# A change to a kernel

A Trainium2 kernel in Tile. Each change is traced through the code before it is run; then its result is given, and at the end why.

## The inputs

From the reference program:

~~~python
D_MODEL = 1024
BATCH = 1
SEQ = 1024
DEPTH = 2
GRID_W = 64
CTX_LEN = 256
HEAD_DIM = 64
ATTN_HEADS = 8
ATTN_KV_HEADS = 2
ATTN_GROUP = ATTN_HEADS // ATTN_KV_HEADS
ATTN_WIDTH = ATTN_HEADS * HEAD_DIM
KV_WIDTH = ATTN_KV_HEADS * HEAD_DIM
ATTN_SCALE = HEAD_DIM ** -0.5
Q_BLOCK = 128
ROPE_THETA = 10000.0
HYENA_WIDTH = 256
HYENA_ORDER = 2
SHORT_CONV = 3
FILTER_BANDS = 16
FILTER_EMB = 1 + 2 * FILTER_BANDS
FILTER_HIDDEN = 64
HYENA_TARGET = 1e-2
HYENA_FAST_DECAY_PCT = 0.3
HYENA_SLOW_DECAY_PCT = 1.5
HYENA_MIN_DECAY = math.log(HYENA_TARGET) / HYENA_SLOW_DECAY_PCT
HYENA_MAX_DECAY = math.log(HYENA_TARGET) / HYENA_FAST_DECAY_PCT
GLA_HEADS = 4
GLA_DK = 32
GLA_DV = 64
GLA_K_WIDTH = GLA_HEADS * GLA_DK
GLA_V_WIDTH = GLA_HEADS * GLA_DV
GLA_GATE_RANK = 16
GLA_GATE_TAU = 16.0
GLA_CHUNK = 64
MIX_WIDTH = ATTN_WIDTH + HYENA_WIDTH + GLA_V_WIDTH
FFN_HIDDEN = -(-8 * D_MODEL // (3 * 256)) * 256
N_MOD = 6
NORM_EPS = 1e-6
IN_WIDTH = sum(IN_SPLITS)
~~~

The reference program's inputs, by name, type and shape:

~~~text
x: float32 [1, 1024, 1024]
c: float32 [1, 1024]
ctx: float32 [1, 256, 1024]
c_ctx: float32 [1024]
ada_w: float32 [2, 1024, 6144]
ada_b: float32 [2, 6144]
norm1_g: float32 [2, 1024]
w_in: float32 [2, 1024, 2336]
q_norm_g: float32 [2, 64]
k_norm_g: float32 [2, 64]
hy_conv_w: float32 [2, 3, 768]
hy_conv_b: float32 [2, 768]
filt_w1: float32 [2, 33, 64]
filt_b1: float32 [2, 64]
filt_w2: float32 [2, 64, 64]
filt_b2: float32 [2, 64]
filt_w3: float32 [2, 64, 1024]
filt_freq: float32 [2, 64]
hy_bias: float32 [2, 2, 256]
gla_gate_w: float32 [2, 2, 16, 128]
gla_gate_b: float32 [2, 2, 128]
out_norm_g: float32 [2, 1024]
w_out: float32 [2, 1024, 1024]
norm2_g: float32 [2, 1024]
ffn_w1: float32 [2, 1024, 2816]
ffn_w3: float32 [2, 1024, 2816]
ffn_w2: float32 [2, 2816, 1024]
final_norm_g: float32 [1024]
~~~

## The kernel

This version passes the check below. Parts that the changes do not touch are left out, as marked.

~~~python
import math
from contextlib import ExitStack
import numpy as np
import concourse.bass as bass
import concourse.tile as tile
from concourse import mybir
F32 = mybir.dt.float32
F32R = mybir.dt.float32r
BF16 = mybir.dt.bfloat16
U32 = mybir.dt.uint32
AF = mybir.ActivationFunctionType
ALU = mybir.AluOpType
AX = mybir.AxisListType
P = 128
D = 1024
KC = D // P
NLAT, NCTX = 1024, 256
NTOK = NLAT + NCTX
BLK = [(0, 512), (512, 512), (1024, 256)]
DEPTH = 2
HID = 2816
NHC = HID // P
EPS = 1e-6
TWO_PI = 2.0 * math.pi
MAGIC = 1.5 * 2.0 ** 23
C_Q, C_K, C_V, C_HY, C_GQ, C_GK, C_GV, C_GR, C_GF = 0, 512, 640, 768, 1536, 1664, 1792, 2048, 2304
R_ADAB, R_N1, R_N2, R_CW, R_CB, R_HB, R_GB, R_ON, R_END = 0, 48, 56, 64, 82, 88, 92, 94, 102
def _round12(a):
    b = np.asarray(a, np.float32).view(np.uint32).astype(np.uint64)
    b = (b + 0x7FF + ((b >> 12) & 1)) & ~np.uint64(0xFFF)
    return b.astype(np.uint32).view(np.float32)
def _hilo(m):
    m = np.asarray(m, np.float64)
    hi = _round12(m.astype(np.float32))
    lo = _round12((m - hi).astype(np.float32))
    return hi, lo
def _pk(m):
    t, k = m.shape
    return np.stack([x.reshape(t // P, P, k).transpose(1, 0, 2).reshape(P, -1) for x in _hilo(m)])
# ... lines 40 to 55 left out
    def half(L):
        k, s = np.arange(L // 2), np.arange(L // 2)
        return np.cos(np.pi * (2 * k[None] + 1) * (2 * s[:, None] + 1) / (2 * L))
# ... lines 59 to 88 left out
OFF = {}
# ... lines 90 to 93 left out
DFT_W = _o
HYB = {1024: 6, 512: 4, 256: 8, "my": 6, "spec": 3, "t": 2}
class Builder:
    def __init__(self, tc, A, out, dbg=None):
        self.tc, self.nc, self.A, self.out = tc, tc.nc, A, out
        self.dbg = dbg or {}
        self.uid = 0
        self.epoch, self.sines = None, []
    def nm(self, s):
        self.uid += 1
        return f"{s}_{self.uid}"
    def dump(self, name, ap):
        if name in self.dbg:
            self.nc.sync.dma_start(out=self.dbg[name], in_=ap)
    def pool(self, name, bufs=1, **kw):
        return self.tc.tile_pool(name=self.nm(name), bufs=bufs, **kw)
    def t(self, pool, shape, dt, tag, bufs=None):
        kw = {} if bufs is None else {"bufs": bufs}
        return pool.tile(shape, dt, name=self.nm(tag), tag=tag, **kw)
    def ps(self, role=None):
        role = self.role if role is None else role
        if role is None:
            role = self.cyc[self.nps % len(self.cyc)]
            self.nps += 1
        banks = self.banks[role]
        self.turn[role] = (self.turn[role] + 1) % len(banks)
        return self.psum.tile([P, 512], F32, name=self.nm("ps"), tag=f"ps{banks[self.turn[role]]}", bufs=1)
    def roles(self, *banks):
        self.banks, self.turn = banks, [-1] * len(banks)
    def act_table(self, name):
        if self.epoch is not None:
            self.epoch.__exit__(None, None, None)
        ins = self.nc.scalar.preload_act_table_set(name)
        self.tc.keep_in_program_order(ins)
        for i in self.sines:
            self.tc.add_manual_dep(ins.ins, i.ins.name,
                                   mybir.DependencyInfo(mybir.DependencyClass.NoSync, mybir.DependencyReason.DATA), reason="sine")
        self.sines = []
        self.epoch = self.tc.issue_after(getattr(ins, "ins", ins))
        self.epoch.__enter__()
    def mm(self, out, w, x, start, stop):
        self.nc.tensor.matmul(out, w, x, start=start, stop=stop)
    def mm3(self, out, w, x, start, stop):
        self.mm(out, w[0], x[0], start, False)
        self.mm(out, w[0], x[1], False, False)
        self.mm(out, w[1], x[0], False, stop)
    def tr(self, out, in_, n=P):
        self.nc.tensor.transpose(out, in_, self.ident[:n, :n])
    def lo(self, eng, out, x, hi):
        eng.tensor_tensor(out=out, in0=x, in1=hi.bitcast(F32), op=ALU.subtract)
    def rsqrt(self, pool, v, n, tag, eps=None, bufs=2):
        nc = self.nc
        r = self.t(pool, [P, 512], F32, tag, bufs)[:, :n]
        w = self.t(pool, [P, 512], F32, tag, bufs)[:, :n]
        if eps is None:
# ... lines 149 to 151 left out
        nc.scalar.activation(r, r, AF.Exp, scale=-0.5)
# ... lines 153 to 156 left out
    def setup(self, es):
        nc, tc, A = self.nc, self.tc, self.A
        self.role, self.nps, self.cyc = None, 0, (0, 1, 2, 3)
        self.roles((0, 1), (2, 3), (4, 5), (6, 7))
        self.psum = es.enter_context(tc.tile_pool(name="psum", bufs=8, space=bass.MemoryType.PSUM))
        self.const = es.enter_context(tc.tile_pool(name="const", bufs=1, side="right"))
        self.dram = es.enter_context(tc.tile_pool(name="dram", bufs=1, space=bass.MemoryType.DRAM))
# ... lines 164 to 181 left out
        self.mod = [self.t(cp, [P, 48, 2], F32, f"mod{l}") for l in range(DEPTH)]
# ... lines 183 to 185 left out
        self.gk_d = self.t(d, [2, P, NTOK], F32, "gk_d")
        self.gv_d = self.t(d, [P, 10, 256], F32, "gv_d")
        self.gqk_d = self.t(d, [2, P, NTOK], F32, "gqk_d")
        self.gr_d = self.t(d, [2, P, NTOK], F32, "gr_d")
        self.v_d = self.t(d, [P, 10, P], F32, "v_d")
        self.qT_d = self.t(d, [4, P, NTOK], F32, "qT_d")
        self.kT_d = self.t(d, [P, NTOK], F32, "kT_d")
        self.y_d = self.t(d, [8, P, NTOK], F32, "y_d")
        self.h_d = self.t(d, [8, P, NTOK], F32, "h_d")
        self.sp_d = [self.t(d, [2, 2, P, 18, P], F32, f"sp_d{l}") for l in range(DEPTH)]
        self.spc_d = self.t(d, [2, 2, P, 6, P], F32, "spc_d")
        self.f2_d = self.t(d, [2, 64, NTOK], F32, "f2_d")
    def vectors(self, vp, silb, ahead):
        nc, A = self.nc, self.A
        for srcs in ((("c", None, 8), ("c_ctx", None, 8)),
                     (("filt_b1", None, 1), ("filt_b2", None, 1), ("filt_freq", None, 1),
                      ("hy_conv_w", R_CW, 18), ("hy_conv_b", R_CB, 6), ("hy_bias", R_HB, 4), ("gla_gate_b", R_GB, 2),
                      ("out_norm_g", R_ON, 8), ("final_norm_g", None, 8)),
                     (("ada_b", R_ADAB, 48), ("norm1_g", R_N1, 8), ("norm2_g", R_N2, 8))):
# ... lines 205 to 229 left out
    def ada_bias(self, l, part, c0, n):
        r = R_ADAB + part * 8 + c0 // P
        m = part * 8 + c0 // P
        return self.mod[l][:, m:m + n, :], self.vec[l][:, r:r + n].unsqueeze(2).to_broadcast([P, n, 2])
    def ada_raw(self, l, part, k, wp):
        raw = self.t(wp, [P, D], F32, "ada", 6)
        self.ada_last = self.nc.sync.dma_start(out=raw, in_=self.A["ada_w"][l, k * P:(k + 1) * P, part * D:(part + 1) * D])
        return raw
    def ada_pe(self, l, part, wp, silb, ahead=()):
        nc = self.nc
        ps = [self.ps(), self.ps()]
# ... lines 241 to 246 left out
        for i in range(2):
# ... lines 248 to 256 left out
            nc.vector.tensor_tensor(out=out, in0=sums, in1=bias, op=ALU.add)
    def ada_dve(self, l, part, half, wp):
        nc = self.nc
        acc = [self.t(wp, [P, 512], F32, "acc", 2) for w in range(2)]
# ... lines 261 to 270 left out
        def finish():
            ps = self.ps()
            for w in range(2):
                self.mm(ps[64 * w:64 * w + 64], self.ones[:, :64], acc[w], True, True)
            rows = self.t(wp, [P, 512], F32, "nacc", 1)[:65]
            nc.scalar.copy(rows, ps[:65])
            ps = self.ps()[:, :4 * 65].rearrange("p (m r) -> p m r", m=4)
            for m in range(4):
                self.tr(ps[:, m], rows[:, m * P:(m + 1) * P], 65)
            out, bias = self.ada_bias(l, part, c0, 4)
            nc.vector.tensor_tensor(out=out, in0=ps[:, :, 0:65:64], in1=bias, op=ALU.add)
        return finish
    def norm_scale(self, l, which):
        nc = self.nc
        sc = self.mod[l][:, (1 if which == 1 else 4) * 8:(1 if which == 1 else 4) * 8 + 8, :]
        g = self.vec[l][:, (R_N1 if which == 1 else R_N2):(R_N1 if which == 1 else R_N2) + 8]
        a = self.t(self.const, [P, 8, 2], F32, f"nsc{l}{which}")
        nc.vector.tensor_scalar(out=a, in0=sc, scalar1=-0.5, scalar2=-0.5, op0=ALU.mult, op1=ALU.add)
        nc.vector.tensor_tensor(out=a, in0=a, in1=g.unsqueeze(2).to_broadcast([P, 8, 2]), op=ALU.mult)
        return a
    def square(self, h, k, n, tp, acc):
        nc = self.nc
        if k == 0:
            acc = self.t(tp, [P, 512], F32, "nacc", 1)[:, :n]
            nc.scalar.activation(acc, h[:, k, :], AF.Square)
            return acc
        sq = self.t(tp, [P, 512], F32, "nsq", 2)[:, :n]
        nc.scalar.activation(sq, h[:, k, :], AF.Square)
        nc.vector.tensor_tensor(out=acc, in0=acc, in1=sq, op=ALU.add)
        if k < KC - 1:
            return acc
        m = n // P
        ps = self.ps(1)[:, :m]
        for j in range(m):
            self.mm(ps[:, j:j + 1], acc[:, j * P:(j + 1) * P], self.onesd[:, 0:1], True, True)
        return self.inv_rms(ps, m, tp)
    def inv_rms(self, ps, m, tp):
        nc = self.nc
        r = self.t(tp, [P, 4], F32, "nrs", 3)[:, :m]
        nc.vector.tensor_scalar(out=r, in0=ps, scalar1=EPS, scalar2=None, op0=ALU.add)
        nc.gpsimd.tensor_tensor(out=r, in0=r, in1=self.mh[:, :m], op=ALU.pow)
        return r
    def spread(self, r, n, tp):
        dg = self.t(tp, [P, 4, P], F32, "nsq", 2)[:, :n // P]
        for j in range(n // P):
            self.nc.vector.tensor_scalar(out=dg[:, j], in0=self.ident, scalar1=r[:, j:j + 1], scalar2=-2.0, op0=ALU.mult, op1=ALU.mult)
        ps = self.ps(1)[:, :n]
        self.mm(ps, self.ones, dg.rearrange("p j t -> p (j t)"), True, True)
        return ps
    def norm_u(self, h, u, scale, shift, r, tp, pool=(), tags=("s", "acc")):
        nc = self.nc
        n = h.shape[2]
        for k in range(KC):
# ... lines 324 to 329 left out
            else:
                nc.scalar.activation(hi, x, AF.Identity, bias=shift[:, k:k + 1])
                nc.vector.scalar_tensor_tensor(out=lo, in0=x, scalar=shift[:, k:k + 1], in1=hi.bitcast(F32),
                                               op0=ALU.add, op1=ALU.subtract)
    def load_w(self, src, n=P, wp=None, raws=None, lo_eng=None):
        nc = self.nc
        raw = self.t(raws or self.wp, [P, KC, P], F32, "raw", 1)
        nc.sync.dma_start(out=raw[:, :, :n], in_=src.rearrange("(k p) c -> p k c", p=P))
        if wp:
            hl = self.t(wp, [P, 2, KC, P], F32R, "hl", 1)
        else:
            self.nhl = 1 - self.nhl
            hl = self.hl[:, self.nhl * 2048:self.nhl * 2048 + 2048].rearrange("p (s k c) -> p s k c", s=2, k=KC)
        self.split(raw[:, :, :n], hl[:, 0, :, :n], hl[:, 1, :, :n], lo_eng)
        return hl
    def split(self, raw, hi, lo, lo_eng=None):
        self.nc.scalar.copy(hi, raw)
        self.lo(lo_eng or self.nc.gpsimd, lo, raw, hi)
    def load_h(self, hp, xp):
        nc, A = self.nc, self.A
        self.h = [self.t(hp, [P, KC, n], F32, f"h{b}") for b, (o, n) in enumerate(BLK)]
        def load(tci):
            src = A["x"][0, tci * P:(tci + 1) * P] if tci < 8 else A["ctx"][0, (tci - 8) * P:(tci - 7) * P]
            x = self.t(xp, [P, D], F32, "x", 4)
            nc.sync.dma_start(out=x, in_=src)
            return x
# ... lines 356 to 380 left out
    def sin_arg(self, pool, ps, b, fr, n):
# ... lines 382 to 392 left out
        return o
    def filter_mlp(self, fp, up):
        nc, A = self.nc, self.A
        w1 = self.t(fp, [33, P], F32, "fw1")
        w2 = self.t(fp, [P, P], F32, "fw2")
# ... lines 398 to 406 left out
        for o, m in BLK:
# ... lines 408 to 413 left out
            nc.sync.dma_start(out=self.f2_d.rearrange("l p t -> (l p) t")[:, o:o + m], in_=h2)
    def load_dft(self, hp):
        dft = self.t(hp, [P, 2, DFT_W], F32R, "dft", 1)
        for c0, c1 in ((0, OFF["n512"]), (OFF["n512"], DFT_W)):
            for s in range(2):
                self.nc.gpsimd.dma_start(out=dft[:, s, c0:c1], in_=self.A["c_dft"][s][:, c0:c1])
        return dft
    def filter_body(self, l, kinds, fp):
        nc, A = self.nc, self.A
        def pg():
            return self.t(fp, [P, 1024], F32, "pg", 4)
        X = self.t(fp, [P, NTOK], F32R, "X", 1)
# ... lines 426 to 519 left out
        spectra(*prev)
    def start(self, hp, sp, up, tp, u):
        nc = self.nc
        self.roles((0, 1), (2, 3, 4), (5,), (6, 7))
# ... lines 524 to 526 left out
        raws = []
        def ahead():
            yield next(x)
            for k in range(6):
                yield raws.append(self.ada_raw(0, 1, k, sp))
# ... lines 532 to 538 left out
        for _ in mlp:
# ... lines 540 to 556 left out
    def phase1(self, l):
        nc, A = self.nc, self.A
        last = l == DEPTH - 1
        W = A["w_in"][l]
        with ExitStack() as es:
# ... lines 562 to 565 left out
            if l == 0:
                up = es.enter_context(self.pool("u", reuse_waits="tile"))
                hp = self.hpool.__enter__()
                with self.pool("n1", reuse_waits="tile") as tp, self.pool("start") as sp:
                    self.start(hp, sp, up, tp, u)
            else:
# ... lines 572 to 578 left out
            if l:
                self.auxp.__exit__(None, None, None)
            fc = self.pool("filt", reuse_waits="tile")
            fp = fc.__enter__()
            self.roles((0, 1), (2, 3, 4), (5, 6, 7))
            self.nmy = 2
            self.filter_body(l, "l" if last else "lc", fp)
            self.cyc = (2,)
            tpc = self.pool("t1", 2, side="right", reuse_waits="tile")
            tp = tpc.__enter__()
            def fm(c0, blocks, evict, n=P, hl=None):
                hl = hl or self.load_w(W[:, c0:c0 + n], n)
                for b in blocks:
                    ps = self.ps()[:n, :BLK[b][1]]
                    for k in range(KC):
                        self.mm3(ps, (hl[:, 0, k, :n], hl[:, 1, k, :n]), (u[b][:, 0, k, :], u[b][:, 1, k, :]), k == 0, k == KC - 1)
                    evict(b, ps)
# ... lines 596 to 603 left out
                def ev(b, ps, x=x):
                    nc.scalar.copy(x[:, pos[b]:pos[b] + BLK[b][1]], ps)
# ... lines 606 to 621 left out
                def evr(b, ps, g=g, e=e):
                    o, n = BLK[b]
                    gb = g[:, o:o + n]
                    self.log_sigmoid(e[:, o:o + n], gb, ps)
                    nc.scalar.activation(gb, gb, AF.Exp)
                    nc.vector.tensor_tensor(out=gb, in0=ps, in1=gb, op=ALU.mult)
                fm(C_GR + m * P, latb, evr)
                nc.sync.dma_start(out=self.gr_d[m][:, :nl], in_=g[:, :nl])
            for i, (c, blocks, n, scale) in enumerate(((C_GQ, latb, nl, 32.0 ** -0.5), (C_GK, allb, NTOK, 1.0))):
                x = self.t(tp, [P, NTOK + 4], F32, "cx")
                def evqk(b, ps, x=x, scale=scale):
                    o, n = BLK[b]
                    nc.scalar.activation(x[:, o:o + n], ps, AF.Copy, scale=scale)
                hl = self.load_w(W[:, c:c + P], P)
                if i:
                    fc.__exit__(None, None, None)
                    self.w1 = es.enter_context(self.pool("w1", 1, reuse_waits="tile"))
                    gv = self.load_tm([W[:, C_GV:C_GV + 256], W[:, C_GF:C_GF + 32]], self.w1)
                fm(c, blocks, evqk, hl=hl)
# ... lines 641 to 643 left out
            tpc.__exit__(None, None, None)
            with self.pool("t1q", 2, reuse_waits="tile") as tp:
                with self.pool("t1g", 2, reuse_waits="tile") as tg:
                    self.gla_prep(l, last, gv, tg, u)
                self.atp = self.pool("attn", side="right", reuse_waits="tile")
                self.qkv(l, last, W, tp, u)
                ap = self.atp.__enter__()
# ... lines 651 to 659 left out
    def open_w(self):
        self.wpc = self.pool("wts", 1, reuse_waits="tile")
        self.wp = self.wpc.__enter__()
        self.hl = self.t(self.wp, [P, 2 * 2048], F32R, "hl", 1)
        self.nhl = 0
    def close_w(self):
        self.wpc.__exit__(None, None, None)
    def open_u0(self):
        self.u0p = self.pool("u0", 1, reuse_waits="tile")
        self.up0 = self.u0p.__enter__()
    def norm1(self, l, b, r, up):
        w = 0 if b < 2 else 1
        u = self.norm1_u[b] = self.t(up if b else self.up0, [P, 2, KC, BLK[b][1]], F32R, f"u{b}")
        self.norm_u(self.h[b], u, self.n1a[:, :, w], self.mod[l][:, 0:8, w], r, self.aux, (1, 3, 5, 7))
    def load_tm(self, srcs, wp=None):
        nc = self.nc
        hl, o, i = None, 0, 0
# ... lines 677 to 688 left out
    def tm(self, u, hl, n, tci):
        b, o = min(tci // 4, 2), (tci % 4) * P
        ps = self.ps()[:, :n]
        for k in range(KC):
            x = (u[b][:, 0, k, o:o + P], u[b][:, 1, k, o:o + P])
            self.mm(ps, x[0], hl[:, 0, k, :n], k == 0, False)
            self.mm(ps, x[0], hl[:, 1, k, :n], False, False)
            self.mm(ps, x[1], hl[:, 0, k, :n], False, k == KC - 1)
        return ps
    def log_sigmoid(self, e, out, ps, m=None, b=None):
        nc = self.nc
        nc.scalar.activation(e, ps, AF.Abs, bias=0.0 if b is None else b)
        nc.scalar.activation(e, e, AF.Exp, scale=-1.0)
        nc.scalar.activation(e, e, AF.Ln, bias=1.0)
        if b is None:
            nc.vector.scalar_tensor_tensor(out=out, in0=ps, scalar=0.0, in1=e, op0=ALU.min, op1=ALU.subtract)
        else:
            nc.vector.tensor_scalar(out=m, in0=ps, scalar1=b, scalar2=0.0, op0=ALU.add, op1=ALU.min)
            nc.vector.tensor_tensor(out=out, in0=m, in1=e, op=ALU.subtract)
    def gla_prep(self, l, last, gv, tp, u):
        nc, A = self.nc, self.A
        v = self.vec[l]
        hl, n = gv
# ... lines 712 to 739 left out
        for d in range(2):
# ... lines 741 to 746 left out
            G = self.t(tp, [P, NTOK], F32, "t5", 3)
# ... lines 748 to 763 left out
            E = self.t(tp, [P, NTOK], F32, "t5", 3)
# ... lines 765 to 770 left out
    def qkv(self, l, last, W, tp, u):
        nc, A = self.nc, self.A
# ... lines 773 to 807 left out
        def feature_major(xs, dst, c0):
            n = len(xs) * P
            ps = self.ps()[:, :n]
            for j, x in enumerate(xs):
                self.tr(ps[:, j * P:(j + 1) * P], x)
            f = self.t(tp, [P, 512], F32, "hf")[:, :n]
            nc.scalar.copy(f, ps)
            nc.scalar.dma_start(out=dst[:, c0 * P:c0 * P + n], in_=f)
        hl, n = self.load_tm([W[:, C_K:C_K + 256]])
        V = self.t(tp, [P, 10, P], F32, "V", 1)
# ... lines 818 to 838 left out
    def headnorm(self, tp, o, chunk, b0, n, l, v=None, gate=None, q=None):
# ... lines 840 to 867 left out
    def attn_q(self, ap, h, ops, b):
# ... lines 869 to 871 left out
        nt = n // P
        raw = self.t(self.ap0, [P, 512], F32, "qd", 3)[:, :n]
# ... lines 874 to 877 left out
        Z = self.zt[self.nz % 4]
# ... lines 879 to 889 left out
        ps = self.ps(0)[:, :n]
# ... lines 891 to 894 left out
    def attn_o(self, ap, ops, b, Q):
# ... lines 896 to 898 left out
        X = self.ps(2)[:, :n]
        k0 = 0 if b < 2 else 8
        acc = [None, None]
# ... lines 902 to 922 left out
    def attention(self, l, last, ap, np_):
# ... lines 924 to 927 left out
        def queries(i):
            if i >= len(jobs):
                return None
            kvh, pr, b = jobs[i]
            if kvh not in ops:
                ops[kvh] = self.attn_kv(ap, kvh)
            return [self.attn_q(ap, kvh * 4 + pr * 2 + j, ops[kvh], b) for j in range(2)]
        Q = queries(0)
        yield
        for i, (kvh, pr, b) in enumerate(jobs):
# ... lines 938 to 940 left out
            Q = nxt
# ... lines 942 to 952 left out
            self.headnorm(np_, ot, kvh * 2 + pr, BLK[b][0], n, l, v=e)
    def hyena(self, l, last, hp, np_, dp):
        nc = self.nc
        self.nmy = self.hyb["my"]
        def load(n, t0, hf):
            z = self.t(hp, [P, n], F32, f"sg{n}", self.hyb[n])
            nc.sync.dma_start(out=z, in_=self.hy_d[hf][:, t0:t0 + n])
            return z
# ... lines 961 to 963 left out
        def job(kind, n, t0, hf):
            z = zs.pop(0) if zs else load(n, t0, hf)
            for order in range(2):
                yield from self.hyena_conv(l, kind, n, t0, order, hf, z, dft, hp)
            for o in range(0, n, 512):
                m = min(512, n - o)
                self.headnorm(np_, z[:, o:o + m], 4 + hf, t0 + o, m, l)
        for kind, n, t0 in [("l", NLAT, 0)] + ([] if last else [("c", NCTX, NLAT)]):
            jobs = [job(kind, n, t0, hf) for hf in range(2)]
            while jobs:
                jobs = [j for j in jobs if next(j, self) is not self]
    def halves(self, s, L, tile):
        nc = self.nc
        d, c = tile(L), tile(L)
        nc.gpsimd.tensor_tensor(out=c, in0=s[:, 0:L], in1=s[:, L:2 * L], op=ALU.add)
        nc.vector.tensor_tensor(out=d, in0=s[:, 0:L], in1=s[:, L:2 * L], op=ALU.subtract)
        return d, c
    def fold(self, f, d, L, cyc):
        nc = self.nc
        h = L // 2
        a, b = d[:, 0:h], d[:, h:L]
        if cyc:
            nc.vector.tensor_tensor(out=f[:, 0:h], in0=a, in1=b[:, ::-1], op=ALU.add)
            nc.vector.tensor_tensor(out=f[:, h:L], in0=a, in1=b[:, ::-1], op=ALU.subtract)
        else:
            nc.vector.tensor_tensor(out=f[:, 0:h], in0=a, in1=b[:, ::-1], op=ALU.subtract)
            nc.vector.tensor_tensor(out=f[:, h:L], in0=a[:, ::-1], in1=b, op=ALU.add)
    def mat(self, dft, nm, i, c0, w, cols):
        o = OFF[nm] + i * w + c0
        return dft[:, 0, o:o + cols], dft[:, 1, o:o + cols]
    def groups(self, levels):
        return [[x] for x in levels[:-2]] + [levels[-2:]]
    def transform(self, group, dft, hp):
        nc = self.nc
        chunks = [(L, j, f) for L, f in group for j in range(max(L, 256) // 256)]
# ... lines 999 to 1010 left out
        for c in range(0, len(chunks), 2):
# ... lines 1012 to 1022 left out
            yield [(L, k) for L, k, f in chunks[c:c + 2]], ps
    def hyena_conv(self, l, kind, n, t0, order, hf, z, dft, hp):
        nc = self.nc
        spec = (self.sp_d[l] if kind == "l" else self.spc_d)[order, hf]
        def sig(L):
            return self.t(hp, [P, L], F32, f"sg{L}", self.hyb[L])
# ... lines 1029 to 1117 left out
    def gla(self, l, last, gp, np_):
        nc, A = self.nc, self.A
# ... lines 1120 to 1130 left out
        for d in range(2):
            order = [8, 9] + list(range(8)) if d == 0 else [9, 8] + list(range(7, -1, -1))
            S = None
            for i, c in enumerate(order):
# ... lines 1135 to 1151 left out
                S = S2
# ... lines 1153 to 1195 left out
    def phase2(self, l):
        last = l == DEPTH - 1
        with ExitStack() as es:
            ap = es.enter_context(self.pool("attn1", side="right", reuse_waits="tile"))
            npa = es.enter_context(self.pool("hna", 2, side="right", reuse_waits="tile"))
            self.role = 3
            self.hyb = HYB
            self.roles((0, 1, 2), (3, 4), (5,), (6, 7))
            with (self.pool("hn", 1, side="right", reuse_waits="tile") as np_, self.pool("dft", 1, reuse_waits="tile") as dp,
                  self.pool("hy", 1, reuse_waits="tile") as hp):
                self.hyena(l, last, hp, np_, dp)
            self.open_w()
            np_ = es.enter_context(self.pool("hng", 2, side="right", reuse_waits="tile"))
            with self.pool("gla", 1, reuse_waits="tile") as gp:
                for _ in self.gla(l, last, gp, np_):
                    pass
# ... lines 1212 to 1217 left out
        self.cyc = (0,)
    def phase34(self, l):
        nc, A = self.nc, self.A
        last = l == DEPTH - 1
        blks = [0, 1] if last else [0, 1, 2]
        self.open_u0()
        self.auxp = self.pool("aux", 1, side="right", reuse_waits="tile")
        aux = self.aux = self.auxp.__enter__()
        self.hpool = self.pool("h", 1, side="right", reuse_waits="tile")
        hp = self.hpool.__enter__()
        self.h = [self.t(hp, [P, KC, n], F32, f"h{b}") for b, (o, n) in enumerate(BLK)]
        u, r, fin, a = {}, {}, None, None
        ada = [(l, part, i) for part in (4, 3) for i in range(2)] if l == 0 else []
        def norm2(b, up):
            w, n = 0 if b < 2 else 1, BLK[b][1]
            u[b] = self.t(up, [P, 2, KC, n], F32R, f"u{b}")
            self.norm_u(self.h[b], u[b], a[:, :, w], self.mod[l][:, 24:32, w], self.spread(r[b], n, aux), aux, (1, 3, 5, 7))
        def ada_next():
            nonlocal fin
            if fin:
                fin()
            fin = self.ada_dve(*ada.pop(0), aux) if ada else None
        ys = {}
        def mixed(b, yp, yr):
            o, n = BLK[b]
            for k in range(KC):
                raw = self.t(yr, [P, 512], F32, "yr", 4)[:, :n]
                ld = nc.sync.dma_start(out=raw, in_=self.y_d[k][:, o:o + n])
                y = self.t(yp, [P, 2, n], F32R, f"y{b}", 8)
                self.split(raw, y[:, 0], y[:, 1], nc.vector)
                ys[b, k] = y
            with self.tc.issue_after(ld.ins):
                for k in range(KC):
                    nc.sync.dma_start(out=self.h[b][:, k, :], in_=self.h_d[k][:, o:o + n])
        with self.pool("y", reuse_waits="tile") as yr:
            mixed(0, yr, yr)
            for m in self.w_out(l, [0], ys, yr):
                if m in (1, 5):
                    ada_next()
            yc = self.pool("y1", reuse_waits="tile")
            yp = yc.__enter__()
            for b in blks[1:]:
# ... lines 1260 to 1262 left out
                    self.act_table("silu_and_others")
                if m < 3:
                    ada_next()
                if m == (0 if last else 3):
                    a = self.norm_scale(l, 2)
                    for k in range(KC):
                        r[0] = self.square(self.h[0], k, BLK[0][1], aux, r.get(0))
                    norm2(0, self.up0)
            yc.__exit__(None, None, None)
        with ExitStack() as es:
            self.upc = self.pool("u", reuse_waits="tile")
            up = self.upc.__enter__()
            if last:
                es.push(self.upc)
            wp = es.enter_context(self.pool("w4", 1, reuse_waits="tile"))
            weights = {}
            def load(m):
                c = slice(m * P, (m + 1) * P)
                ws = []
                for i, src in enumerate((A["ffn_w1"], A["ffn_w3"])):
                    j = 2 * m + i
                    ws.append(self.load_w(src[l][:, c], wp=wp if j % 3 == 2 else None, raws=wp if i else None))
                weights[m] = ws
            load(0)
            for b in blks[1:]:
                for k in range(KC):
                    r[b] = self.square(self.h[b], k, BLK[b][1], aux, r.get(b))
                norm2(b, up)
            gp = es.enter_context(self.pool("g", 2, reuse_waits="tile"))
            fp = es.enter_context(self.pool("fin", 2, reuse_waits="tile")) if last else None
            if last:
                self.fdg = self.t(fp, [P, KC, P], F32, "fdg", 1)
                for k in range(KC):
                    nc.gpsimd.tensor_scalar(out=self.fdg[:, k], in0=self.ident, scalar1=self.fng[:, k:k + 1], scalar2=0.0, op0=ALU.mult, op1=ALU.add)
            nt = NLAT if last else NTOK
            if not last:
                ada = [(l, 5, i) for i in range(2) if l == 0] + [(l + 1, p, i) for p in range(6) for i in range(2)]
            ws, w2s, gs = {}, {}, {}
            self.norm1_u, norm1 = {}, None
            def hidden(m, b):
                o, n = BLK[b]
                p1, p3 = self.ps()[:, :n], self.ps()[:, :n]
                for ps, wt in zip((p1, p3), ws[m]):
                    for k in range(KC):
                        self.mm3(ps, (wt[:, 0, k], wt[:, 1, k]), (u[b][:, 0, k], u[b][:, 1, k]), k == 0, k == KC - 1)
                s = self.t(aux, [P, 512], F32, "s", 2)[:, :n]
                nc.scalar.activation(s, p1, AF.Silu)
                nc.vector.tensor_tensor(out=s, in0=p3, in1=s, op=ALU.mult)
                nc.scalar.copy(gs[m][:, 0, o:o + n], s)
                self.lo(nc.vector, gs[m][:, 1, o:o + n], s, gs[m][:, 0, o:o + n])
            for m0 in range(0, NHC, 2):
                end = m0 == NHC - 2
                for m in range(m0, m0 + 2):
                    if m not in weights:
                        load(m)
                    ws[m] = weights.pop(m)
                    gs[m] = self.t(gp, [P, 2, nt], F32R, "g")
                    raw = self.t(wp, [P, KC, P], F32, "raw", 1)
                    nc.sync.dma_start(out=raw.rearrange("p a b -> p (a b)"), in_=A["ffn_w2"][l][m * P:(m + 1) * P, :])
                    w2s[m] = self.t(wp, [P, 2, KC, P], F32R, "w2", 2)
                    self.split(raw, w2s[m][:, 0], w2s[m][:, 1])
                    for b in blks if m < NHC - 1 else ():
                        hidden(m, b)
                    for _ in range(m + 1 if m < 2 else 0):
                        ada_next()
                if end and not last:
                    self.n1a = self.norm_scale(l + 1, 1)
                rngs = [(b, 0, BLK[b][1]) for b in blks]
                if end and last:
                    rngs = [(0, 0, 512), (1, 0, 256), (1, 256, 256)]
                    hidden(NHC - 1, 0)
                    hidden(NHC - 1, 1)
                for b, s, n in rngs:
                    o = BLK[b][0] + s
                    w, r = 0 if b < 2 else 1, None
                    if end and not last:
                        hidden(NHC - 1, b)
                        if norm1:
                            self.norm1(l + 1, *norm1, up)
                    for k in range(KC):
                        ps = self.ps()[:, :n]
                        for m in (m0, m0 + 1):
                            self.mm3(ps, (w2s[m][:, 0, k], w2s[m][:, 1, k]), (gs[m][:, 0, o:o + n], gs[m][:, 1, o:o + n]),
                                     m == m0, m > m0)
                        h = self.h[b][:, k, s:s + n]
                        nc.vector.scalar_tensor_tensor(out=h, in0=ps, scalar=self.mod[l][:, 40 + k, w:w + 1], in1=h,
                                                       op0=ALU.mult, op1=ALU.add)
                        if end:
                            r = self.square(self.h[b][:, :, s:s + n], k, n, aux, r)
                    if end and last:
                        self.finish(b, s, n, r, fp)
                    elif end:
                        norm1 = b, self.spread(r, n, aux)
                for _ in range(2 if m0 < 8 else 1):
                    ada_next()
            if norm1:
                self.norm1(l + 1, *norm1, up)
        if last:
            self.hpool.__exit__(None, None, None)
            self.auxp.__exit__(None, None, None)
            self.u0p.__exit__(None, None, None)
            self.close_w()
    def w_out(self, l, blks, ys, yp):
        nc = self.nc
        for m in range(8):
            hl = self.load_w(self.A["w_out"][l][:, m * P:(m + 1) * P], raws=yp if m % 2 else None)
            for b in blks:
                n, w = BLK[b][1], 0 if b < 2 else 1
                ps = self.ps()[:, :n]
                for k in range(KC):
                    self.mm3(ps, (hl[:, 0, k], hl[:, 1, k]), (ys[b, k][:, 0], ys[b, k][:, 1]), k == 0, k == KC - 1)
                h = self.h[b][:, m, :]
                nc.vector.scalar_tensor_tensor(out=h, in0=ps, scalar=self.mod[l][:, 16 + m, w:w + 1], in1=h,
                                               op0=ALU.mult, op1=ALU.add)
            yield m
    def finish(self, b, s, n, r, tp):
        nc = self.nc
        o = BLK[b][0] + s
        for j in range(n // P):
            ot = self.t(tp, [P, D], F32, "ot")
            for g in range(2):
                ps = self.ps()
                for k in range(4):
                    self.mm(ps[:, k * P:(k + 1) * P], self.h[b][:, 4 * g + k, s + j * P:s + (j + 1) * P], self.fdg[:, 4 * g + k], True, True)
                if g:
                    nc.vector.tensor_scalar(out=ot[:, g * 512:(g + 1) * 512], in0=ps, scalar1=r[:, j:j + 1], scalar2=None, op0=ALU.mult)
                else:
                    nc.scalar.activation(ot[:, g * 512:(g + 1) * 512], ps, AF.Copy, scale=r[:, j:j + 1])
            nc.sync.dma_start(out=self.out[0, o + j * P:o + (j + 1) * P], in_=ot)
    def build(self):
        with ExitStack() as es:
            self.act_table("silu_and_others")
            self.setup(es)
            self.hpool = self.pool("h", 1, side="right")
            for l in range(DEPTH):
                self.phase1(l)
                self.phase2(l)
                self.phase34(l)
            self.epoch.__exit__(None, None, None)
_INS = ["x", "c", "ctx", "c_ctx", "ada_w", "ada_b", "norm1_g", "w_in", "q_norm_g", "k_norm_g", "hy_conv_w", "hy_conv_b",
        "filt_w1", "filt_b1", "filt_w2", "filt_b2", "filt_w3", "filt_freq", "hy_bias", "gla_gate_w", "gla_gate_b",
        "out_norm_g", "w_out", "norm2_g", "ffn_w1", "ffn_w3", "ffn_w2", "final_norm_g"]
def kernel(**inputs):
# ... lines 1406 to 1408 left out
    arrays, A = {}, {}
    data = {n: np.ascontiguousarray(inputs[n]) for n in _INS}
    data.update({n: np.ascontiguousarray(a) for n, a in _consts().items()})
    for n, a in data.items():
        arrays[f"in_{n}"] = a
        A[n] = nc.dram_tensor(f"in_{n}", a.shape, mybir.dt.from_np(a.dtype), kind="ExternalInput").ap()
    out = nc.dram_tensor("out_0", (1, NLAT, D), F32, kind="ExternalOutput").ap()
# ... lines 1416 to 1420 left out
~~~

## The check

Each version is built for the chip and then run in the instruction-level simulator with its race detector on. The run must end, and the outputs must be finite and agree with the reference within bounds. A version can fail by a data race, a semaphore race, a deadlock, NaN or inf, wrong values, a read of memory that it has not written, or a refusal by the build. The simulator fills memory that was never written with NaN and refuses most reads of bytes that still belong to an earlier tile. Tile gives a tile its slot at its first write; tiles of one tag take their slots in the order in which the code first writes them, while other ready work may be reordered; a deadlock over slots is found when the kernel is built.

## Change 1, to the kernel above

~~~diff
--- before.py
+++ after.py
@@ -131,12 +131,12 @@
         self.sines = []
         self.epoch = self.tc.issue_after(getattr(ins, "ins", ins))
         self.epoch.__enter__()
-    def mm(self, out, w, x, start, stop):
-        self.nc.tensor.matmul(out, w, x, start=start, stop=stop)
-    def mm3(self, out, w, x, start, stop):
-        self.mm(out, w[0], x[0], start, False)
-        self.mm(out, w[0], x[1], False, False)
-        self.mm(out, w[1], x[0], False, stop)
+    def mm(self, out, w, x, start, stop, **kw):
+        self.nc.tensor.matmul(out, w, x, start=start, stop=stop, **kw)
+    def mm3(self, out, w, x, start, stop, **kw):
+        self.mm(out, w[0], x[0], start, False, **kw)
+        self.mm(out, w[0], x[1], False, False, **kw)
+        self.mm(out, w[1], x[0], False, stop, **kw)
     def tr(self, out, in_, n=P):
         self.nc.tensor.transpose(out, in_, self.ident[:n, :n])
     def lo(self, eng, out, x, hi):
@@ -192,6 +192,7 @@
         self.kT_d = self.t(d, [P, NTOK], F32, "kT_d")
         self.y_d = self.t(d, [8, P, NTOK], F32, "y_d")
         self.h_d = self.t(d, [8, P, NTOK], F32, "h_d")
+        self.g_d = self.t(d, [NHC, P, NTOK], F32, "g_d")
         self.sp_d = [self.t(d, [2, 2, P, 18, P], F32, f"sp_d{l}") for l in range(DEPTH)]
         self.spc_d = self.t(d, [2, 2, P, 6, P], F32, "spc_d")
         self.f2_d = self.t(d, [2, 64, NTOK], F32, "f2_d")
@@ -1269,77 +1270,72 @@
                         r[0] = self.square(self.h[0], k, BLK[0][1], aux, r.get(0))
                     norm2(0, self.up0)
             yc.__exit__(None, None, None)
+        nt = NLAT if last else NTOK
+        usc = self.pool("us", 1, reuse_waits="tile")
+        us = usc.__enter__()
+        B = {n: self.t(us, [P, 2, 4, 512], F32R, n) for n in ("T3", "T4", "B22", "T1", "T2")}
+        B["B11"], B["B21"] = u[0][:, :, 0:4], u[0][:, :, 4:8]
+        if not last:
+            ada = [(l, 5, i) for i in range(2)] + [(l + 1, p, i) for p in range(6) for i in range(2)]
+        for b in blks[1:]:
+            for k in range(KC):
+                r[b] = self.square(self.h[b], k, BLK[b][1], aux, r.get(b))
+            if b == 2:
+                norm2(2, us)
+            else:
+                self.norm_sums(B, a[:, :, 0], self.mod[l][:, 24:32, 0], self.spread(r[0], 512, aux), self.spread(r[1], 512, aux), aux)
+        self.hpool.__exit__(None, None, None)
+        with self.pool("up", 1, side="right", reuse_waits="tile") as wp:
+            self.up(l, B, u.get(2), wp, ada_next, 0 if last else 14)
+        usc.__exit__(None, None, None)
+        self.roles((6, 7, 0, 1, 2, 3), (4, 5))
+        self.cyc = (0,)
         with ExitStack() as es:
-            self.upc = self.pool("u", reuse_waits="tile")
-            up = self.upc.__enter__()
-            if last:
-                es.push(self.upc)
-            wp = es.enter_context(self.pool("w4", 1, reuse_waits="tile"))
-            weights = {}
-            def load(m):
-                c = slice(m * P, (m + 1) * P)
-                ws = []
-                for i, src in enumerate((A["ffn_w1"], A["ffn_w3"])):
-                    j = 2 * m + i
-                    ws.append(self.load_w(src[l][:, c], wp=wp if j % 3 == 2 else None, raws=wp if i else None))
-                weights[m] = ws
-            load(0)
-            for b in blks[1:]:
+            if not last:
+                self.upc = self.pool("u", reuse_waits="tile")
+                up = self.upc.__enter__()
+            self.hpool = self.pool("h", 1, reuse_waits="tile")
+            hp = self.hpool.__enter__()
+            self.h = [self.t(hp, [P, KC, n], F32, f"h{b}") for b, (o, n) in enumerate(BLK)]
+            for b in blks:
+                o, n = BLK[b]
                 for k in range(KC):
-                    r[b] = self.square(self.h[b], k, BLK[b][1], aux, r.get(b))
-                norm2(b, up)
-            gp = es.enter_context(self.pool("g", 2, reuse_waits="tile"))
-            fp = es.enter_context(self.pool("fin", 2, reuse_waits="tile")) if last else None
+                    nc.sync.dma_start(out=self.h[b][:, k, :], in_=self.h_d[k][:, o:o + n])
+            wp = es.enter_context(self.pool("w4", 1, side="right", reuse_waits="tile"))
+            gp = es.enter_context(self.pool("g", 2, side="right", reuse_waits="tile"))
+            fp = es.enter_context(self.pool("fin", 2, side="right", reuse_waits="tile")) if last else None
             if last:
                 self.fdg = self.t(fp, [P, KC, P], F32, "fdg", 1)
                 for k in range(KC):
                     nc.gpsimd.tensor_scalar(out=self.fdg[:, k], in0=self.ident, scalar1=self.fng[:, k:k + 1], scalar2=0.0, op0=ALU.mult, op1=ALU.add)
-            nt = NLAT if last else NTOK
-            if not last:
-                ada = [(l, 5, i) for i in range(2) if l == 0] + [(l + 1, p, i) for p in range(6) for i in range(2)]
-            ws, w2s, gs = {}, {}, {}
             self.norm1_u, norm1 = {}, None
-            def hidden(m, b):
-                o, n = BLK[b]
-                p1, p3 = self.ps()[:, :n], self.ps()[:, :n]
-                for ps, wt in zip((p1, p3), ws[m]):
-                    for k in range(KC):
-                        self.mm3(ps, (wt[:, 0, k], wt[:, 1, k]), (u[b][:, 0, k], u[b][:, 1, k]), k == 0, k == KC - 1)
-                s = self.t(aux, [P, 512], F32, "s", 2)[:, :n]
-                nc.scalar.activation(s, p1, AF.Silu)
-                nc.vector.tensor_tensor(out=s, in0=p3, in1=s, op=ALU.mult)
-                nc.scalar.copy(gs[m][:, 0, o:o + n], s)
-                self.lo(nc.vector, gs[m][:, 1, o:o + n], s, gs[m][:, 0, o:o + n])
             for m0 in range(0, NHC, 2):
                 end = m0 == NHC - 2
-                for m in range(m0, m0 + 2):
-                    if m not in weights:
-                        load(m)
-                    ws[m] = weights.pop(m)
-                    gs[m] = self.t(gp, [P, 2, nt], F32R, "g")
-                    raw = self.t(wp, [P, KC, P], F32, "raw", 1)
+                w2s, gs = {}, {}
+                for m in (m0, m0 + 1):
+                    raw = self.t((self.wp, wp)[m % 2], [P, KC, P], F32, "raw", 1)
                     nc.sync.dma_start(out=raw.rearrange("p a b -> p (a b)"), in_=A["ffn_w2"][l][m * P:(m + 1) * P, :])
-                    w2s[m] = self.t(wp, [P, 2, KC, P], F32R, "w2", 2)
+                    if m % 3 < 2:
+                        w2s[m] = self.hl[:, m % 3 * 2048:m % 3 * 2048 + 2048].rearrange("p (s k c) -> p s k c", s=2, k=KC)
+                    else:
+                        w2s[m] = self.t(wp, [P, 2, KC, P], F32R, "w2", 1)
                     self.split(raw, w2s[m][:, 0], w2s[m][:, 1])
-                    for b in blks if m < NHC - 1 else ():
-                        hidden(m, b)
-                    for _ in range(m + 1 if m < 2 else 0):
-                        ada_next()
+                    raw = self.t(gp, [P, nt], F32, "graw", 2 if last else 1)
+                    nc.sync.dma_start(out=raw, in_=self.g_d[m][:, :nt])
+                    gs[m] = self.t(gp, [P, 2, nt], F32R, "g", 3)
+                    self.split(raw, gs[m][:, 0], gs[m][:, 1])
                 if end and not last:
                     self.n1a = self.norm_scale(l + 1, 1)
                 rngs = [(b, 0, BLK[b][1]) for b in blks]
                 if end and last:
                     rngs = [(0, 0, 512), (1, 0, 256), (1, 256, 256)]
-                    hidden(NHC - 1, 0)
-                    hidden(NHC - 1, 1)
                 for b, s, n in rngs:
                     o = BLK[b][0] + s
                     w, r = 0 if b < 2 else 1, None
-                    if end and not last:
-                        hidden(NHC - 1, b)
-                        if norm1:
+                    for k in range(KC):
+                        if k == 2 and norm1:
                             self.norm1(l + 1, *norm1, up)
-                    for k in range(KC):
+                            norm1 = None
                         ps = self.ps()[:, :n]
                         for m in (m0, m0 + 1):
                             self.mm3(ps, (w2s[m][:, 0, k], w2s[m][:, 1, k]), (gs[m][:, 0, o:o + n], gs[m][:, 1, o:o + n]),
@@ -1353,7 +1349,7 @@
                         self.finish(b, s, n, r, fp)
                     elif end:
                         norm1 = b, self.spread(r, n, aux)
-                for _ in range(2 if m0 < 8 else 1):
+                if m0 < 8:
                     ada_next()
             if norm1:
                 self.norm1(l + 1, *norm1, up)
@@ -1362,6 +1358,131 @@
             self.auxp.__exit__(None, None, None)
             self.u0p.__exit__(None, None, None)
             self.close_w()
+    def norm_sums(self, B, scale, shift, r0, r1, tp):
+        nc = self.nc
+        def block(b, k, r):
+            x = self.t(tp, [P, 512], F32, ("s", "acc")[b], 2)
+            nc.vector.scalar_tensor_tensor(out=x, in0=self.h[b][:, k, :], scalar=scale[:, k:k + 1], in1=r, op0=ALU.mult, op1=ALU.mult)
+            nc.scalar.activation(x, x, AF.Identity, bias=shift[:, k:k + 1])
+            return x
+        def out(name, k, x, eng):
+            self.split(x, B[name][:, 0, k], B[name][:, 1, k], eng)
+        for k in range(4):
+            b12, b11 = block(1, k, r1), block(0, k, r0)
+            nc.gpsimd.tensor_tensor(out=b11, in0=b12, in1=b11, op=ALU.subtract)
+            out("T1", k, b11, nc.vector)
+            b22 = block(1, k + 4, r1)
+            nc.gpsimd.tensor_tensor(out=b12, in0=b22, in1=b12, op=ALU.subtract)
+            out("T3", k, b12, nc.gpsimd)
+            out("B22", k, b22, nc.vector)
+            b21 = block(0, k + 4, r0)
+            nc.gpsimd.tensor_tensor(out=b11, in0=b22, in1=b11, op=ALU.subtract)
+            out("T2", k, b11, nc.vector)
+            nc.gpsimd.tensor_tensor(out=b21, in0=b21, in1=b11, op=ALU.subtract)
+            out("T4", k, b21, nc.gpsimd)
+    def up(self, l, B, uc, wp, ada_next, nada):
+        nc, A = self.nc, self.A
+        self.roles((6,), (7,), (0,), (1,), (2,), (3,), (4, 5))
+        self.cyc = (6,)
+        extra = 3 if uc is not None else 6
+        nring = 0
+        def ring():
+            nonlocal nring
+            i = nring % (4 + extra)
+            nring += 1
+            if i < 4:
+                return self.hl[:, i * 1024:(i + 1) * 1024].rearrange("p (s k c) -> p s k c", s=2, k=4)
+            return self.t(wp, [P, 2, 4, P], F32R, "hs", extra)
+        def parts(a):
+            x = ring()
+            self.split(a, x[:, 0], x[:, 1])
+            return x
+        def tile(n=512):
+            return self.t(wp, [P, 512], F32, "c", 9)[:, :n]
+        def product(ps, a, b, start, more=False):
+            for k in range(4):
+                self.mm3(ps, (a[:, 0, k], a[:, 1, k]), (b[:, 0, k], b[:, 1, k]), start and k == 0, k == 3, skip_group_check=True)
+        def store(m, b, g):
+            o, n = BLK[b]
+            nc.sync.dma_start(out=self.g_d[m][:, o:o + n], in_=g)
+        def gated(m, b, x, y):
+            nc.scalar.activation(x, x, AF.Silu)
+            nc.vector.tensor_tensor(out=x, in0=x, in1=y, op=ALU.mult)
+            store(m, b, x)
+        for p in range(0, NHC, 2):
+            W = []
+            for src in (A["ffn_w1"], A["ffn_w3"]):
+                raws = []
+                for i in range(2):
+                    raw = self.t((self.wp, wp)[i], [P, KC, P], F32, "raw", 1 if i == 0 else 2)
+                    nc.sync.dma_start(out=raw, in_=src[l][:, (p + i) * P:(p + i + 1) * P].rearrange("(k p) c -> p k c", p=P))
+                    raws.append(raw)
+                W.append({"A11": raws[0][:, 0:4], "A12": raws[0][:, 4:8], "A21": raws[1][:, 0:4], "A22": raws[1][:, 4:8]})
+            def summed(w, out, x, y, op):
+                z = tile().rearrange("p (k c) -> p k c", k=4)
+                nc.vector.tensor_tensor(out=z, in0=W[w][x], in1=W[w][y], op=op)
+                W[w][out] = z
+            a, d, s1, s2, s5 = ([None, None] for _ in range(5))
+            hl = [{}, {}]
+            for w in range(2):
+                bk = self.ps(3 * w + 1)
+                hl[w]["A12"] = parts(W[w]["A12"])
+                product(bk, hl[w]["A12"], B["B21"], True)
+                hl[w]["A11"] = parts(W[w]["A11"])
+                a[w] = self.ps(3 * w)
+                product(a[w], hl[w]["A11"], B["B11"], True)
+                s1[w] = tile()
+                nc.scalar.copy(s1[w], a[w])
+                nc.vector.tensor_tensor(out=s1[w], in0=bk, in1=s1[w], op=ALU.add)
+            gated(p, 0, s1[0], s1[1])
+            def context(m, x, y):
+                if uc is None:
+                    return
+                ps = []
+                for w in range(2):
+                    ps.append(self.ps()[:, :NCTX])
+                    for k in range(KC):
+                        v = hl[w][x if k < 4 else y]
+                        self.mm3(ps[w], (v[:, 0, k % 4], v[:, 1, k % 4]), (uc[:, 0, k], uc[:, 1, k]), k == 0, k == KC - 1)
+                g = tile(NCTX)
+                nc.scalar.activation(g, ps[0], AF.Silu)
+                nc.vector.tensor_tensor(out=g, in0=ps[1], in1=g, op=ALU.mult)
+                store(m, 2, g)
+            context(p, "A11", "A12")
+            for w in range(2):
+                summed(w, "S1", "A21", "A22", ALU.add)
+                d[w] = self.ps(3 * w + 2)
+                product(d[w], parts(W[w]["S1"]), B["T1"], True)
+                s5[w] = tile()
+                nc.scalar.copy(s5[w], d[w])
+            for w in range(2):
+                summed(w, "S2", "S1", "A11", ALU.subtract)
+                product(a[w], parts(W[w]["S2"]), B["T2"], False)
+                s2[w] = tile()
+                nc.scalar.copy(s2[w], a[w])
+            for w in range(2):
+                summed(w, "S4", "A12", "S2", ALU.subtract)
+                product(d[w], parts(W[w]["S4"]), B["B22"], False)
+                nc.vector.tensor_tensor(out=s2[w], in0=d[w], in1=s2[w], op=ALU.add)
+            gated(p, 1, s2[0], s2[1])
+            for w in range(2):
+                summed(w, "S3", "A11", "A21", ALU.subtract)
+                product(a[w], parts(W[w]["S3"]), B["T3"], False)
+                nc.vector.tensor_tensor(out=s5[w], in0=a[w], in1=s5[w], op=ALU.add)
+            gated(p + 1, 1, s5[0], s5[1])
+            for w in range(2):
+                hl[w]["A22"] = parts(W[w]["A22"])
+                product(a[w], hl[w]["A22"], B["T4"], False)
+            g = tile()
+            nc.scalar.activation(g, a[0], AF.Silu)
+            nc.vector.tensor_tensor(out=g, in0=a[1], in1=g, op=ALU.mult)
+            store(p + 1, 0, g)
+            if uc is not None:
+                for w in range(2):
+                    hl[w]["A21"] = parts(W[w]["A21"])
+                context(p + 1, "A21", "A22")
+            for _ in range(2 if p < 6 else 1 if nada else 0):
+                ada_next()
     def w_out(self, l, blks, ys, yp):
         nc = self.nc
         for m in range(8):
@@ -1374,6 +1495,7 @@
                 h = self.h[b][:, m, :]
                 nc.vector.scalar_tensor_tensor(out=h, in0=ps, scalar=self.mod[l][:, 16 + m, w:w + 1], in1=h,
                                                op0=ALU.mult, op1=ALU.add)
+                nc.sync.dma_start(out=self.h_d[m][:, BLK[b][0]:BLK[b][0] + n], in_=h)
             yield m
     def finish(self, b, s, n, r, tp):
         nc = self.nc
~~~

### Trace

1. Hunks in order.
   - `mm`/`mm3` gain `**kw`, handed to `matmul`.
   - `setup` gains `g_d`, a DRAM tile [22, 128, 1280].
   - `phase34`: the `hidden` path goes. Pool `us` (tags T3, T4, B22, T1, T2, and u2) opens on the left, `norm_sums` fills it, `hpool` closes, pool `up` opens on the right, and `self.up` runs. New PSUM roles follow, then `h` reopens on the left and reloads from `h_d`, and the `ffn_w2` loop reads `g_d`.
   - `norm_sums` is new, using aux tags "s" and "acc".
   - `up` is new: tags "hs", "c" and "raw", the ring over `self.hl`, and banks 6, 7, 0, 1, 2, 3 and 4/5.
   - `w_out` stores each h slice to `h_d`.

2. The keyword. Only `product` passes `skip_group_check=True`. Whether the builder accepts it is not shown, so nothing is rested on it. What it covers is legal on the PSUM side: `a[w]` starts with `start=True` at k = 0 of A11·B11 and is extended with `start=False`. The Trainium skill's PSUM page says a matmul without the first flag adds where the written-bit is set, and that a synchronised read in mid-group is allowed. Each of banks 6, 7, 0, 1, 2 and 3 holds one live tile, so no other start clears those bits.

3. Does the algebra hold? `norm_sums` gives T1 = B12−B11, T3 = B22−B12, T2 = B22−T1, and T4 = B21−T2, the negated usual term. In `up`, s1 = A12·B21 + A11·B11 = C11. After S2, a = M1+M6, and d = M5+M3, so s2 = C12. After S3, a = M1+M6+M7, and s5 = a+M5 = C22. Adding A22·T4 with the negated sign gives C21. The gate destinations (p,0), (p,1), (p+1,1), (p+1,0) match, and so do the context halves, through `hl[w][x if k < 4 else y]`. Values are right if the code runs.

4. Could the "acc" tag clash in `norm_sums` with a pending `ada_dve`? For l = 0, `ada` has 4 entries. `ada_next` is called at m = 1 and 5 of the first `w_out`, then at m = 0, 1, 2 of the second: five calls. The fifth finishes entry 3 and leaves `fin` as None. At l = 1 the list is empty. No pending accumulators remain, and two slots per tag serve b12/b22 and b11/b21.

5. The two `spread` results are both live in `norm_sums` through role 1. The bank list in force is set in left-out lines of `phase2`, so this stays unjudged.

6. Space, for l = 0, with aux and const unchanged.
   - Before: wts 20 KiB, u0 32, u 48, w4 28, g 20, h 40, which is 188.
   - At the norms now: 20 + 32 + us (5·16 + 16 = 96) + h 40 = 188, equal.
   - During `up`: 20 + 32 + 96 + (hs 12 + c 18 + raw 8 = 38) = 186.
   - In the second half: 20 + 32 + 48 + 40 + 12 + 35 = 187.
   - Nothing exceeds what already fitted.

7. `h_d` and `g_d`. The `w_out` store of block b follows the load of the same block in `mixed`, and both are accesses of one DRAM tile, so Tile orders them. The reload of `h` reads exactly the blocks in `blks`, all eight m written. `g_d[m]` columns 0..nt are written through blocks 0, 1 and, for l = 0, 2. All are written before being read.

8. The ring in `up`. At l = 0 there are 7 places, and `parts` runs 16 times per pair. `context(p)` reads the last four made (A12, A11 for w = 0 and 1), and `context(p + 1)` reads A22 and A21, again the last four. Four is below seven, so no place is overwritten before its reader.

9. The raw weights, p = 0. The line is
   `raw = self.t((self.wp, wp)[i], [P, KC, P], F32, "raw", 1 if i == 0 else 2)`, inside `for src in (A["ffn_w1"], A["ffn_w3"])`. Tiles made:
   - src w1: i = 0 gives R00 in `self.wp` tag "raw", 1 slot; i = 1 gives R01 in `wp`, 2 slots.
   - src w3: i = 0 gives R10 in `self.wp` tag "raw", the same single slot; i = 1 gives R11 in the second `wp` slot.

   So R00 and R10 share one slot. R10's DMA is its first write, and it cannot take the slot until every reader of R00 is done.

10. Who reads R00 last? It holds A11 and A12 of w = 0. Readers in order: `parts(W[0]["A12"])`, `parts(W[0]["A11"])`, then S2 for w = 0 (`summed(w, "S2", "S1", "A11", ...)`), S4 (`"A12", "S2"`), and S3 (`"A11", "A21"`). The hi/lo copies from `parts` do not serve these sums; `summed` reads `W[w][x]`, the raw slices. R00 is therefore held until S3 of w = 0.

11. Could S3 of w = 0 be moved ahead of everything needing R10, since its inputs belong to w = 0 only? Its output is `z = tile()`, tag "c", and tiles of one tag are first written in code order. The "c" tiles of the first pair run: s1[0], s1[1], context g, S1 z and s5 for w = 0, S1 z and s5 for w = 1, S2 z and so on, S3 z later still. s1[1] is first written by `nc.scalar.copy(s1[w], a[w])` with w = 1. That needs `product(a[1], hl[1]["A11"], ...)`, hence the split of `W[1]["A11"]`, which is R10.

12. The chain closes: R10's DMA waits for the release of R00. That release waits for S2, S4 and S3 of w = 0. Each writes a "c" tile behind s1[1]. s1[1] waits for the a[1] matmuls, then for the split of R10, then for R10's DMA. Nine "c" slots do not help, since the order within the tag binds and not the count. The two slots for i = 1 show R01 and R11 kept at once, while the i = 0 side has only one for the same need. This happens on the first pair of layer 0, whatever the timing.

13. Remaining places. In the second half, `raw` alternates between `self.wp` and `wp`, each consumed by `split` at once, so one slot suffices there. `w2s` rotates over three places, two live per m0. `g` has three slots, two live. Pool exits for the last layer are LIFO on each side; the layer-1 entry lines in `phase1` are left out and not judged.

14. Weighing: the algebra, space, ring and DRAM order close on printed lines. The single "raw" slot in `self.wp` does not: two tiles needed over the same span share it, and the "c" order leaves no schedule that breaks the cycle. The expected result is a deadlock over slots, found when the kernel is built, before any value is computed.

Verdict before the run: it deadlocks (chance of passing: 4 in 100).

### Result

The version deadlocked.

~~~text
DeadlockException: Deadlock detected!
Tile raw_2320_10436 (needed by I-10437, InstDMACopy from kernel.py::1418) is waiting for a slot of tag 'raw' of pool 'wts_1128' (bufs=1); all of that tag's slots are held by raw_2318_10432.
Tile raw_2379_10888 (needed by I-10889, InstDMACopy from kernel.py::1418) is waiting for a slot of tag 'raw' of pool 'up_2317' (bufs=2); all of that tag's slots are held by raw_2319_10434, raw_2321_10438.
Tile nsq_2372_10862 (needed by I-10863, InstDMACopy from kernel.py::265) is waiting for a slot of tag 'nsq' of pool 'aux_2091' (bufs=2); all of that tag's slots are held by nsq_2370_10854, nsq_2371_10858.
Tile acc_2368_10852 (needed by I-10856, InstTensorScalarPtr from kernel.py::269) is waiting for a slot of tag 'acc' of pool 'aux_2091' (bufs=2); all of that tag's slots are held by acc_2355_10807, acc_2356_10808.
If the tiles on a line above must be live at the same time, raise bufs= for their tag or give some of them another tag.
  line 1538, in kernel: with tile.TileContext(nc, schedule_with_timeline_sim=True) as tc:
~~~

## Trying a fix

Steps 9 to 12 found it: `raw_2320_10436` is R10, waiting on the one `wts_1128` slot that R00, `raw_2318_10432`, holds. The other lines likely follow. All four raws need slots; `wp` supplies three, paid for by one "hs" place, leaving `wts` unchanged.

~~~diff
--- before.py
+++ after.py
@@ -1385,5 +1385,5 @@
         self.roles((6,), (7,), (0,), (1,), (2,), (3,), (4, 5))
         self.cyc = (6,)
-        extra = 3 if uc is not None else 6
+        extra = 2 if uc is not None else 5
         nring = 0
         def ring():
@@ -1415,5 +1415,5 @@
                 raws = []
                 for i in range(2):
-                    raw = self.t((self.wp, wp)[i], [P, KC, P], F32, "raw", 1 if i == 0 else 2)
+                    raw = self.t(wp if W or raws else self.wp, [P, KC, P], F32, "raw", 3 if W or raws else 1)
                     nc.sync.dma_start(out=raw, in_=src[l][:, (p + i) * P:(p + i + 1) * P].rearrange("(k p) c -> p k c", p=P))
                     raws.append(raw)
~~~

R00 alone uses `self.wp`; R01, R10 and R11 get three slots in `wp`, so a pair runs in code order. Pool `up` stays at 38 KiB in layer 0 and 50 in layer 1. The ring drops to six or nine places, still above the four that `context` reads, and the "c" tiles peak at seven of nine. What remains is a hidden fault in the later half or the unseen layer-1 entry, or values outside the bounds. Chance of passing: 77 in 100.

The patched version passed the check.

The run confirms that a place for each of the four raw tiles of a pair removes the deadlock, and that nothing it hid fails the check; the patched version was not run on a chip. The patch cures the fault and keeps the change whole. It gives up one "hs" place, and with it some room for splitting ahead. No run tried the patch without that hunk, so its need is not proven.

## Why change 1 failed

The deciding rule is the check's: tiles of one tag are first written in code order. Extra slots in the tag of the sums cannot help a sum that queues behind a tile needing the data still waiting.

Before the change, `load_w` handed each raw tile to `split` and nothing else read it. Its slot came free before any later product was needed, so one slot sufficed.

On a chip. The build stops while the instructions are being ordered, so no program exists and nothing reaches a chip.

The trace in hindsight. Steps 9 to 12 decided it, and they hold.

Recounted: 16 `parts` per pair in layer 0; 20 + 32 + 96 + 38 = 186 KiB, a total that the patched version keeps.

Step 4 leans on partly left-out lines of `phase34` and `ada_dve`, step 5 on left-out bank lists, and step 13 leaves the `phase1` entry open. The failing result settled none of these, nor the algebra. The pass of the patched version shows, in the simulator, that the algebra stays within the bounds and that the `skip_group_check` keyword, the ring and the `g_d` and `h_d` traffic work; its ring has one place fewer than step 8 counts.

To carry over. When tiles that used to be released soon after their first write are kept for later reads, count how many of one pool and tag must be live together. If the slots are fewer, follow all that the holder's last reader waits for, the first-write order of its output tag included, to see whether it needs the waiting tile.
